# A change to a kernel

A Trainium2 kernel in Tile. Each change is traced through the code before it is run; then its result is given, and at the end why.

## The inputs

From the reference program:

~~~python
D_MODEL = 2048
BATCH = 1
SEQ = 256
DEPTH = 2
N_MIXERS = 2
N_ATTN = (DEPTH + 1) // 2
N_HGRN = DEPTH // 2
ATTN_HEAD_DIM = 64
ATTN_HEADS = D_MODEL // ATTN_HEAD_DIM
ATTN_KV_HEADS = ATTN_HEADS // 8
ATTN_GROUP = ATTN_HEADS // ATTN_KV_HEADS
WINDOW = 128
BLOCK = 128
ATTN_Q_DIM = ATTN_HEADS * ATTN_HEAD_DIM
ATTN_KV_DIM = ATTN_KV_HEADS * ATTN_HEAD_DIM
ATTN_IN_DIM = ATTN_Q_DIM + 2 * ATTN_KV_DIM
ATTN_SCALE = 1.0 / math.sqrt(ATTN_HEAD_DIM)
HGRN_EXPAND = 128
HGRN_HEADS = D_MODEL // HGRN_EXPAND
HGRN_DK = HGRN_EXPAND
HGRN_DV = D_MODEL // HGRN_HEADS
HGRN_FDIM = HGRN_HEADS * HGRN_DK
HGRN_IDIM = HGRN_HEADS * HGRN_DV
HGRN_IN_DIM = 2 * HGRN_FDIM + 2 * HGRN_IDIM
HGRN_SCALE = 1.0 / math.sqrt(HGRN_DK)
CHUNK = 64
D_FF = 4 * D_MODEL
N_MOD = 6
EPS = 1e-6
kernel_name = "hybrid_swa_hgrn2_block"
_first_inputs = setup_inputs
_narrow_inputs = setup_inputs
~~~

The reference program's inputs, by name, type and shape:

~~~text
x: float32 [1, 256, 2048]
c: float32 [1, 2048]
mod_w: float32 [2, 2048, 12288]
mod_b: float32 [2, 12288]
norm_mix: float32 [2, 2048]
norm_mlp: float32 [2, 2048]
attn_w_in: float32 [1, 2048, 2560]
attn_w_out: float32 [1, 2048, 2048]
attn_q_gain: float32 [1, 64]
attn_k_gain: float32 [1, 64]
attn_sinks: float32 [1, 32]
hgrn_w_in: float32 [1, 2048, 8192]
hgrn_w_out: float32 [1, 2048, 2048]
hgrn_o_gain: float32 [1, 16, 128]
hgrn_lb_logits: float32 [2, 2048]
mlp_w1: float32 [2, 2048, 8192]
mlp_w2: float32 [2, 8192, 2048]
~~~

## The kernel

This version passes the check below. Parts that the changes do not touch are left out, as marked.

~~~python
from contextlib import ExitStack
import concourse.bass as bass
import concourse.tile as tile
from concourse import mybir
from concourse._compat import with_exitstack
F32 = mybir.dt.float32
F32R = mybir.dt.float32r
I32 = mybir.dt.int32
AF = mybir.ActivationFunctionType
ALU = mybir.AluOpType
AX = mybir.AxisListType
P = 128
T = 256
D = 2048
KB = 16
F = 8192
NCHUNK = F // D
EPS = 1e-6
HEADS = 32
HD = 64
NQ = 16
HG = 16
NRAW = 5
LAG = 2
GA = 12
DT = 3
DV = 1
UN = 3
NB = 4
NW = 5
NCST = 553
class Queue:
    def __init__(self, tc, engine, last, pin):
        self.tc, self.engine, self.last, self.pin = tc, engine, last, pin
    def __getattr__(self, name):
        fn = getattr(self.engine, name)
        def call(*args, **kw):
            r = fn(*args, **kw)
            if self.pin and self.last:
                self.tc.add_manual_dep(
                    r.ins, self.last[-1],
                    mybir.DependencyInfo(mybir.DependencyClass.NoSync, mybir.DependencyReason.DATA),
                    reason="issue order")
            self.last[:] = [r.ins.name]
            return r
        return call
@with_exitstack
def trunk(ctx, tc, a, out):
    nc = tc.nc
    dve, act, sp, pool_q = nc.vector, nc.scalar, nc.sync, nc.gpsimd
    last = []
    pe, pep = Queue(tc, nc.tensor, last, False), Queue(tc, nc.tensor, last, True)
    const = ctx.enter_context(tc.tile_pool(name="const", bufs=1))
    wpool = ctx.enter_context(tc.tile_pool(name="wpool", bufs=NW))
    xpool = ctx.enter_context(tc.tile_pool(name="xpool", bufs=1))
    tmp = ctx.enter_context(tc.tile_pool(name="tmp", bufs=2))
    psum = ctx.enter_context(tc.tile_pool(name="psum", bufs=1, space=bass.MemoryType.PSUM))
    cst = const.tile([P, NCST], F32, tag="cst", name="cst")
    sp.dma_start(out=cst, in_=a["cst"])
    cond = const.tile([P, D], F32, tag="cond", name="cond")
    xt = [xpool.tile([P, 4, T], F32, tag=f"x{k}", name=f"x{k}") for k in range(4)]
    X = [xt[k // 4][:, k % 4, :] for k in range(KB)]
    col = iter(range(0, NCST))
    def part(n):
        c = next(col)
        for _ in range(n - 1):
            next(col)
        return cst[:, c:c + n]
# ... lines 69 to 76 left out
    ones = const.tile([P, P], F32, tag="ones", name="ones")
    dve.memset(ones, 1.0)
    epsc = const.tile([P, 1], F32, tag="epsc", name="epsc")
    dve.memset(epsc, EPS)
    mods = const.tile([P, 2, 96], F32, tag="mods", name="mods")
    cth = const.tile([P, KB], F32, tag="cth", name="cth")
# ... lines 83 to 85 left out
    for i in range(4):
        cd = tmp.tile([P, 4, P], F32, tag="w", name="cd", bufs=3)
        for j in range(4):
            dve.tensor_scalar(out=cd[:, j, :], in0=ident, scalar1=ccol[:, 4 * i + j:4 * i + j + 1],
                              scalar2=None, op0=ALU.mult)
        cb = psum.tile([P, 2 * T], F32, tag="mm", name="cb", bufs=3)
        pe.matmul(cb, lhsT=ones, rhs=cd, start=True, stop=True)
        act.copy(out=cond[:, i * 2 * T:(i + 1) * 2 * T], in_=cb)
    lb = const.tile([P, HG], F32, tag="lb", name="lb")
    om = const.tile([P, HG], F32, tag="om", name="om")
# ... lines 96 to 107 left out
    def rsqrt(v, y, t, b):
        dve.tensor_scalar(out=y.bitcast(I32), in0=v.bitcast(I32), scalar1=-0.5,
                          scalar2=float(0x5F3759DF), op0=ALU.mult, op1=ALU.add)
        dve.tensor_scalar(out=b, in0=v, scalar1=-0.5, scalar2=None, op0=ALU.mult)
        for _ in range(3):
            dve.tensor_tensor(out=t, in0=y, in1=y, op=ALU.mult)
            dve.tensor_tensor(out=t, in0=t, in1=b, op=ALU.mult)
            dve.scalar_tensor_tensor(out=y, in0=t, scalar=1.5, in1=y, op0=ALU.add, op1=ALU.mult)
    seq = []
    wpos = []
    def put(items, mod_items=(), per=None):
        mod_items = list(mod_items)
        n = len(items)
        done = 0
        for i, it in enumerate(items):
            want = -(-len(mod_items) * (i + 1) // n) if per is None else min(len(mod_items), per(i))
            while done < want:
                seq.append(mod_items[done])
                done += 1
            wpos.append(len(seq))
            seq.append(("w", len(wpos) - 1, it))
        seq.extend(mod_items[done:])
    def mods_of(l, which, k0=0, n=KB):
        return [("m", l, which * 16 + j) for j in range(k0, k0 + n)]
    def two(l, w1, w2, k0, n):
        return [e for p in zip(mods_of(l, w1, k0, n), mods_of(l, w2, k0, n)) for e in p]
    def gsets(sets_, base):
        return [("g", l, w * 16 + k, q, a["mod_g"][base + s, q])
                for s, (l, w, k) in enumerate(sets_) for q in range(4)]
    SH1, SC1, G1, SH2, SC2, G2 = range(6)
    KH = KB // 2
    seq += two(0, SC1, SH1, 0, KH)
    put([a["ain"][0, i] for i in range(10)], two(0, SC1, SH1, KH, KH), per=lambda i: (3 * i) // 2)
    put([a["ain"][1, i] for i in range(10)],
        gsets([(0, G1, 4 * s) for s in range(4)], 0), per=lambda i: 4 * ((i + 1) // 2) if i < 9 else 16)
    put([a["aout"][n] for n in range(16)],
        gsets([(0, w, k) for k in (0, 4) for w in (SC2, SH2)], 4) + two(0, SC2, SH2, KH, KH),
        per=lambda i: GA if i < 2 else GA + (i - 1) * (32 - GA) // 14)
    put([a["m1h"][0, i] for i in range(8)])
    put([a["m1h"][1, i] for i in range(8)])
    rest = []
    for c in range(NCHUNK):
        if c > 0:
            rest += [a["mlp1a"][(c - 1) * 16 + n] for n in range(16)]
        rest += [a["mlp2"][0, n * NCHUNK + c] for n in range(16)]
    put(rest, mods_of(0, G2) + two(1, SC1, SH1, 0, KB) + mods_of(1, G1))
    put([a["hin"][i] for i in range(64)], two(1, SC2, SH2, 0, KB))
    put([a["hout"][n] for n in range(16)])
    rest = []
    for c in range(NCHUNK):
        rest += [a["mlp1b"][c * 16 + n] for n in range(16)]
        rest += [a["mlp2"][1, n * NCHUNK + c] for n in range(16)]
    put(rest, mods_of(1, G2), per=lambda i: i // 4 + 1)
    raws = {}
    st = {"load": 0, "prep": 0, "w": 0}
    W = {}
    ready = set()
    def load_to(p):
        while st["load"] <= p and st["load"] < len(seq):
            e = seq[st["load"]]
            r = wpool.tile([P, D], F32, tag="raw", name="raw", bufs=NRAW)
            sp.dma_start(out=r, in_=a["mod_w"][e[1], e[2]] if e[0] == "m" else e[-1])
            raws[st["load"]] = r
            st["load"] += 1
    load_to(1)
    for k in range(4):
        sp.dma_start(out=xt[k], in_=a["x"][k])
    def prep_one():
        p = st["prep"]
        load_to(p)
        e = seq[p]
        r = raws.pop(p)
        if e[0] == "m":
            dve.tensor_tensor_reduce(out=r, in0=r, in1=cond, scale=1.0, scalar=0.0,
                                     op0=ALU.mult, op1=ALU.add,
                                     accum_out=mods[:, e[1], e[2]:e[2] + 1])
        elif e[0] == "g":
            gemv(*e[1:4], r)
        else:
            W[e[1]] = []
            for i in range(2):
                part = r[:, i * (D // 2):(i + 1) * (D // 2)]
                wh = wpool.tile([P, D // 2], F32R, tag="wh", name="wh")
                wl = wpool.tile([P, D // 2], F32R, tag="wl", name="wl")
                act.copy(out=wh, in_=part)
                dve.tensor_tensor(out=wl, in0=part, in1=wh.bitcast(F32), op=ALU.subtract)
                W[e[1]].append((wh, wl))
        st["prep"] += 1
        if e[0] == "m":
            ready.add(e[1:])
        load_to(p + NRAW)
    def gemv(l, col, q, r):
        if q == 0:
            st["gv"] = mmtile()
        gv = st["gv"]
        for k in range(4):
            pe.matmul(gv[32 * k:32 * k + 32, :], lhsT=cst[:, 4 * q + k:4 * q + k + 32],
                      rhs=r[:, k * 2 * T:(k + 1) * 2 * T], start=(q == 0), stop=(q == 3))
        if q == 3:
            row = wt(2 * T)
            act.copy(out=row, in_=gv)
            def fin():
                tp = psum.tile([P, 4, P], F32, tag="sm", name="gt", bufs=1)
                for j in range(4):
                    pep.transpose(tp[:, j, :], row[:, j * P:(j + 1) * P], ident)
                dve.tensor_reduce(out=mods[:, l, col:col + 4],
                                  in_=tp.rearrange("p j (g c) -> p j g c", c=32)[:, :, :, 0],
                                  axis=AX.X, op=ALU.add)
                ready.update((l, col + j) for j in range(4))
            fin()
    def prep_mods(l, which, upto=KB):
        while any((l, which * 16 + k) not in ready for k in range(upto)):
            if any(e[0] == "m" and e[1:] == (l, which * 16 + k) or e[0] == "g" and e[1] == l
                   and 0 <= which * 16 + k - e[2] < 4
                   for k in range(upto) for e in seq[st["prep"]:]):
                prep_one()
            else:
                hook()
    class Feed:
        def __init__(self, l, half, rbs):
            self.a, self.k, self.H = (l, half, rbs), 0, []
        def poll(self, upto=KB):
            l, half, rbs = self.a
            while self.k < upto and all((l, w * 16 + self.k + j) in ready for j in range(2)
                                        for w in ((SH1, SC1) if half == 0 else (SH2, SC2))):
                mod_prep(l, half, self.k, 2)
                for j in range(2):
                    self.H.append(make_h(l, half, rbs, self.k + j, 0))
                self.k += 2
        def need(self, upto):
            while self.k < upto:
                l, half, _ = self.a
                sh, sc = (SH1, SC1) if half == 0 else (SH2, SC2)
                prep_mods(l, sh, self.k + 2)
                prep_mods(l, sc, self.k + 2)
                self.poll(upto)
    def ahead(extra):
        w = min(st["w"] + extra, len(wpos) - 1)
        while st["prep"] <= wpos[w]:
            prep_one()
    bg = []
    bgst = {"slot": 0, "n": 0}
    def later(delay, fn):
        bg.append((bgst["slot"] + delay, bgst["n"], fn))
        bgst["n"] += 1
        bg.sort(key=lambda e: (e[0], e[1]))
    def hook():
        bgst["slot"] += 1
        while bg and bg[0][0] <= bgst["slot"]:
            bg.pop(0)[2]()
    def flush():
        while bg:
            hook()
    def mmtile():
        return psum.tile([P, 2 * T], F32, tag="mm", name="mm", bufs=3)
    def wtile(key, kb):
        wh, wl = W[key][kb // KH]
        c = slice((kb % KH) * P, (kb % KH + 1) * P)
        return wh[:, c], wl[:, c]
    def mm_std(op, evac, count=1, fold=False):
        keys = list(range(st["w"], st["w"] + count))
        ahead(count - 1)
        pss = [mmtile() for _ in keys]
        for kb in range(KB):
            while op[kb] is None:
                hook()
            for i, key in enumerate(keys):
                wh, wl = wtile(key, kb)
                if fold:
                    three(pss[i][:, :T], wh, wl, op[kb], kb == 0, kb == KB - 1)
                else:
                    pe.matmul(pss[i], lhsT=wh, rhs=op[kb][:, :2 * T], start=(kb == 0), stop=False)
                    pe.matmul(pss[i][:, :T], lhsT=wl, rhs=op[kb][:, :T], start=False,
                              stop=(kb == KB - 1))
                if (kb * count + i) % 4 == 3:
                    hook()
        for i, key in enumerate(keys):
            evac(pss[i])
            W.pop(key)
        st["w"] += count
        ahead(LAG - 1)
    def three(ps, wh, wl, o, first, last):
        pe.matmul(ps, lhsT=wh, rhs=o[:, :T], start=first, stop=False)
        pe.matmul(ps, lhsT=wh, rhs=o[:, T:2 * T], start=False, stop=False)
        pe.matmul(ps, lhsT=wl, rhs=o[:, :T], start=False, stop=last)
    def mm_u(op, evac):
        key = st["w"]
        ahead(0)
        ps = mmtile()
        for kb in range(KB):
            wh, wl = wtile(key, kb)
            u = op[kb]
            pe.matmul(ps[:, :T + 2], lhsT=wh, rhs=u[:, :T + 2], start=(kb == 0), stop=False)
            pe.matmul(ps[:, :T], lhsT=wh, rhs=u[:, T + 2:], start=False, stop=False)
            pe.matmul(ps[:, :T + 2], lhsT=wl, rhs=u[:, :T + 2], start=False, stop=(kb == KB - 1))
            if kb % 4 == 3:
                hook()
        sc = tmp.tile([P, 1], F32, tag="swc", name="swc", bufs=4)
        dve.tensor_reduce(out=sc, in_=ps[:, T:T + 2], axis=AX.X, op=ALU.add)
        evac(ps[:, :T], sc)
        W.pop(key)
        st["w"] += 1
        ahead(LAG - 1)
    def mm_half(op, half, evac):
        key = st["w"]
        ahead(0)
        ps = mmtile()
        for u in range(2):
            wh, wl = W[key][u]
            for k in range(KH):
                three(ps[:, u * T:(u + 1) * T], wh[:, k * P:(k + 1) * P], wl[:, k * P:(k + 1) * P],
                      op[half * KH + k], k == 0, k == KH - 1)
                if k % 4 == 3:
                    hook()
        evac(ps)
        W.pop(key)
        st["w"] += 1
        ahead(LAG - 1)
    def mm_v(op, half, ps, first, last):
        key = st["w"]
        ahead(0)
        for k in range(KH):
            wh, wl = W[key][k // 4]
            c = slice((k % 4) * T, (k % 4 + 1) * T)
            o = op[half * KH + k]
            for b in range(2):
                f = first and k == 0 and b == 0
                hs = slice(b * P, (b + 1) * P)
                ls = slice(T + b * P, T + (b + 1) * P)
                d = ps[:, b * T:(b + 1) * T]
                pe.matmul(d, lhsT=o[:, hs], rhs=wh[:, c], start=f, stop=False)
                pe.matmul(d, lhsT=o[:, ls], rhs=wh[:, c], start=False, stop=False)
                pe.matmul(d, lhsT=o[:, hs], rhs=wl[:, c], start=False,
                          stop=(last and k == KH - 1 and b == 1))
            if k % 2 == 1:
                hook()
        W.pop(key)
        st["w"] += 1
    def wt(cols=T, name="w"):
        return tmp.tile([P, cols], F32, tag="w", name=name, bufs=3)
    def total(ps, out_t):
        t = wt()
        act.copy(out=t, in_=ps[:, T:])
        dve.tensor_tensor(out=out_t, in0=ps[:, :T], in1=t, op=ALU.add)
    def hilo(opt, src_t):
        act.copy(out=opt[:, :T], in_=src_t)
        dve.tensor_tensor(out=opt[:, T:2 * T], in0=src_t, in1=opt[:, :T].bitcast(F32), op=ALU.subtract)
    nstate = {}
    def norm_add(kb):
        sq = wt()
        act.activation(out=sq, in_=X[kb], func=AF.Square)
        if kb == 0:
            nstate["ss"] = psum.tile([P, T], F32, tag="pv", name="ss", bufs=1)
        g = slice((kb % 4) * 32, (kb % 4 + 1) * 32)
        pe.matmul(nstate["ss"][g, :], lhsT=ones[:, :32], rhs=sq, start=(kb < 4), stop=(kb >= 12))
        if kb == KB - 1:
            nstate["sc"] = wt()
            act.copy(out=nstate["sc"], in_=nstate["ss"])
    def norm_rstd():
        ss = psum.tile([P, 2], F32, tag="sm", name="sst", bufs=1)
        for b in range(2):
            pe.matmul(ss[:, b:b + 1], lhsT=nstate["sc"][:, b * P:(b + 1) * P], rhs=quad,
                      start=True, stop=True)
        sm = tmp.tile([P, 8], F32, tag="nsm", name="nsm")
        dve.tensor_scalar(out=sm[:, 0:2], in0=ss, scalar1=1.0 / D, scalar2=EPS,
                          op0=ALU.mult, op1=ALU.add)
        rsqrt(sm[:, 0:2], sm[:, 2:4], sm[:, 4:6], sm[:, 6:8])
        dg = tmp.tile([P, T], F32, tag="dg", name="dg", bufs=1)
        for b in range(2):
            dve.tensor_scalar(out=dg[:, b * P:(b + 1) * P], in0=ident, scalar1=sm[:, 2 + b:3 + b],
                              scalar2=None, op0=ALU.mult)
        nstate["dg"] = dg
    def norm_bcast():
        rb = psum.tile([P, T], F32, tag="sm", name="rb", bufs=1)
        pe.matmul(rb, lhsT=ones, rhs=nstate["dg"], start=True, stop=True)
        rbs = tmp.tile([P, T], F32, tag="rbs", name="rbs", bufs=1)
        act.copy(out=rbs, in_=rb)
        return rbs
    def norm_finish():
        norm_rstd()
        return norm_bcast()
    gsc = const.tile([P, 4, KB], F32, tag="gsc", name="gsc")
    def mod_bias(l, which, k0=0, n=KB):
        s = mods[:, l, which * 16 + k0: which * 16 + k0 + n]
        dve.tensor_tensor(out=s, in0=s, in1=modb[:, l, which * 16 + k0: which * 16 + k0 + n],
                          op=ALU.add)
    def mod_prep(l, half, k0=0, n=KB):
        sh, sc = (SH1, SC1) if half == 0 else (SH2, SC2)
        mod_bias(l, sh, k0, n)
        mod_bias(l, sc, k0, n)
        g = l * 2 + half
        dve.scalar_tensor_tensor(out=gsc[:, g, k0:k0 + n],
                                 in0=mods[:, l, sc * 16 + k0: sc * 16 + k0 + n], scalar=1.0,
                                 in1=gains[:, g, k0:k0 + n], op0=ALU.add, op1=ALU.mult)
    def make_h(l, half, rbs, kb, s):
        sh = SH1 if half == 0 else SH2
        g = l * 2 + half
        t = tmp.tile([P, T], F32, tag="ht", name="ht", bufs=2)
        dve.scalar_tensor_tensor(out=t, in0=X[kb], scalar=gsc[:, g, kb:kb + 1], in1=rbs,
                                 op0=ALU.mult, op1=ALU.mult)
        shc = mods[:, l, sh * 16 + kb: sh * 16 + kb + 1]
        h = optile(sets[s], kb)
        act.activation(out=h[:, :T], in_=t, func=AF.Identity, bias=shc)
        dve.scalar_tensor_tensor(out=h[:, T:2 * T], in0=t, scalar=shc, in1=h[:, :T].bitcast(F32),
                                 op0=ALU.add, op1=ALU.subtract)
        return h
    sets = ["h", "o"]
    def optile(s, kb, dt=F32R):
        return xpool.tile([P, 2 * T + 2], dt, tag=f"{s}{kb}", name=f"{s}{kb}")
    def make_u(l, half, kb):
        g = gsc[:, l * 2 + half, kb:kb + 1]
        u = optile(sets[0], kb)
        act.activation(out=u[:, :T], in_=X[kb], func=AF.Copy, scale=g)
        act.copy(out=u[:, T:T + 2], in_=ustate["sw"][:, kb, :].bitcast(F32))
        dve.scalar_tensor_tensor(out=u[:, T + 2:], in0=X[kb], scalar=g, in1=u[:, :T].bitcast(F32),
                                 op0=ALU.mult, op1=ALU.subtract)
        return u
    def start_u(l, half):
        sh = SH1 if half == 0 else SH2
        c = mods[:, l, sh * 16: sh * 16 + KB]
        sw = tmp.tile([P, KB, 2], F32R, tag="sw", name="swt", bufs=1)
        act.copy(out=sw[:, :, 0], in_=c)
        dve.tensor_tensor(out=sw[:, :, 1], in0=c, in1=sw[:, :, 0].bitcast(F32), op=ALU.subtract)
        ustate["sw"] = sw
        ustate["next"] = (l, half)
        ustate["U"] = [None] * KB
    def resid(l, which, n, ps):
        dve.scalar_tensor_tensor(out=X[n], in0=ps[:, :T], scalar=mods[:, l, which * 16 + n: which * 16 + n + 1],
                                 in1=X[n], op0=ALU.mult, op1=ALU.add)
    def evac_res(l, which, n):
        def f(ps):
            resid(l, which, n, ps)
            finish_x(n)
        return f
    ustate = {"U": None, "next": None}
    def finish_x(n):
        if ustate["next"] is not None:
            ustate["U"][n] = make_u(*ustate["next"], n)
        if n < KB - 1:
            later(2, lambda: norm_add(n))
        elif ustate["next"] is None:
            norm_add(n)
    for k in range(KB):
        norm_add(k)
    rbs = norm_finish()
    feed = Feed(0, 0, rbs)
    feed.need(KH)
    H = feed.H
    ahead(LAG - 1)
    O = [None] * KB
    with tc.tile_pool(name="attn", bufs=2) as ap:
        dist = ap.tile([P, T], F32, tag="dist", name="dist", bufs=1)
        pool_q.dma_start(out=dist, in_=a["dist"])
        kz = [ap.tile([P, 2, T], F32, tag=f"kz{g}", name=f"kz{g}", bufs=1) for g in range(4)]
        for t in kz:
            dve.memset(t, 0.0)
        vnat = ap.tile([P, 2, T], F32, tag="vnat", name="vnat", bufs=1)
        kqs = ap.tile([P, 1], F32, tag="kqs", name="kqs", bufs=1)
        dve.scalar_tensor_tensor(out=kqs, in0=kq[:, 0:1], scalar=HD ** -0.5, in1=kq[:, 1:2],
                                 op0=ALU.mult, op1=ALU.mult)
        sl = [slice(hh * HD, (hh + 1) * HD) for hh in range(2)]
        cut = [slice(0, P), slice(P, 384)]
        qts = {}
        rq = {}
        nsink = sink
        dve.tensor_scalar(out=nsink, in0=sink, scalar1=-1.0, scalar2=None, op0=ALU.mult)
        def flat(t):
            return t.rearrange("p a b -> p (a b)")
        def head_rstd(sqs, mul):
            ss = psum.tile([P, T], F32, tag="sm", name="ssq", bufs=1)
            for u, sq in enumerate(sqs):
                pep.matmul(ss[32 * u:32 * u + 32, :], lhsT=sel, rhs=sq, start=True, stop=True)
            n = 32 * len(sqs)
            sc = wt()
            act.copy(out=sc[:n], in_=ss[:n])
            box = {}
            def fin():
                tp = psum.tile([P, 2, P], F32, tag="sm", name="sst", bufs=1)
                for b in range(2):
                    pep.transpose(tp[:, b, :n], sc[:n, b * P:(b + 1) * P], ident[:n, :n])
                v = ap.tile([P, 4, 8], F32, tag="qw", name="qw", bufs=2)
# ... lines 489 to 498 left out
        def evac_k(ps, part):
            ks = ap.tile([P, 2 * T], F32, tag="qt", name="ks", bufs=3)
            dve.tensor_tensor(out=ks, in0=ps, in1=part, op=ALU.add)
            sq = wt(2 * T)
            act.activation(out=sq, in_=ks, func=AF.Square)
            def f1():
                fin = head_rstd([sq[:, u * T:(u + 1) * T] for u in range(2)], inv)
                later(1, lambda: f2(fin))
            def f2(fin):
                r = fin()
                rx = wt(2 * T)
                dve.tensor_copy(out=rx.rearrange("p (c d) -> p c d", d=HD),
                                in_=r[:, :8].unsqueeze(2).to_broadcast([P, 8, HD]))
                later(1, lambda: f3(rx))
            def f3(rx):
                rb = psum.tile([P, 2 * T], F32, tag="sm", name="rbk", bufs=1)
                for i in range(4):
                    pep.matmul(rb[:, i * P:(i + 1) * P], lhsT=rx[:, i * P:(i + 1) * P], rhs=ident,
                              start=True, stop=True)
                kn = ap.tile([P, 2, T], F32, tag="qt", name="kn", bufs=3)
                dve.scalar_tensor_tensor(out=flat(kn), in0=ks, scalar=kqs[:, 0:1], in1=rb,
                                         op0=ALU.mult, op1=ALU.mult)
                for g in range(4):
                    j, hh = divmod(g, 2)
                    act.copy(out=kz[g][sl[hh], hh, :], in_=kn[sl[hh], j, :])
                    pool_q.dma_start(out=kz[g][sl[1 - hh], 1 - hh, :], in_=kn[sl[hh], j, :])
            later(1, f1)
        def evac_q(i, ps, part):
            qt = ap.tile([P, 2 * T], F32, tag="qt", name="qt", bufs=3)
            dve.tensor_tensor(out=qt, in0=ps, in1=part, op=ALU.add)
            sq = wt(2 * T)
            act.activation(out=sq, in_=qt, func=AF.Square)
            for u in range(2):
                qts[2 * i + u] = qt[:, u * T:(u + 1) * T]
            sqs = [sq[:, u * T:(u + 1) * T] for u in range(2)]
            def f1():
                fin = head_rstd(sqs, slope2[:, 4 * i:4 * i + 4])
                later(1, lambda: f2(fin))
            def f2(fin):
                rq[i] = fin()
                for j in range(2):
                    later(1 + 2 * j, lambda n=2 * i + j: pair(n))
            later(1, f1)
        def pair(n):
            g, r = n // 4, n % 2
            qt = qts.pop(n)
            S1 = psum.tile([P, 2, T], F32, tag="sA", name="S1", bufs=2)
            S0 = psum.tile([P, 2, P], F32, tag="sA", name="S0", bufs=2)
            pep.matmul(S0, lhsT=qt[:, :P], rhs=kz[g][:, :, :P], start=True, stop=True)
            pep.matmul(S1, lhsT=qt[:, P:], rhs=kz[g], start=True, stop=True)
            Ss = [S0, S1]
            sm = ap.tile([P, 5, 4], F32, tag="asm", name="asm", bufs=2)
            m, nm, es, l, ri = (sm[:, i, :] for i in range(5))
            L = ap.tile([P, 2, 384], F32, tag="L", name="L", bufs=2)
            Ls = [L[:, hh, :] for hh in range(2)]
            for hh in range(2):
                for b in range(2):
                    c = 4 * r + 2 * b + hh
                    dve.scalar_tensor_tensor(out=Ls[hh][:, cut[b]], in0=Ss[b][:, hh, :],
                                             scalar=rq[n // 2][:, c:c + 1], in1=dist[:, P * (1 - b):],
                                             op0=ALU.mult, op1=ALU.add)
            for b in range(2):
                dve.tensor_reduce(out=m.rearrange("p (h b) -> p h b", b=2)[:, :, b],
                                  in_=L[:, :, cut[b]], axis=AX.X, op=ALU.max)
            def heads(t):
                return t.rearrange("p (h b) -> p h b", b=2)
            def per_head(t):
                return t[:, 2 * n:2 * n + 2].unsqueeze(2).to_broadcast([P, 2, 2])
            dve.tensor_tensor(out=heads(nm), in0=heads(m), in1=per_head(nslope), op=ALU.mult)
            dve.tensor_tensor(out=heads(nm), in0=heads(nm), in1=per_head(nsink), op=ALU.min)
            dve.tensor_tensor(out=heads(es), in0=heads(nm), in1=per_head(nsink), op=ALU.subtract)
            act.activation(out=es, in_=es, func=AF.Exp)
            for hh in range(2):
                for b in range(2):
                    i = 2 * hh + b
                    act.activation(out=Ls[hh][:, cut[b]], in_=Ls[hh][:, cut[b]], func=AF.Exp,
                                   scale=2.0 ** (-8.0 * (2 * n + hh + 1) / HEADS),
                                   bias=nm[:, i:i + 1], accum_out=l[:, i:i + 1])
            dve.tensor_tensor(out=l, in0=l, in1=es, op=ALU.add)
            dve.reciprocal(out=ri, in_=l)
            for hh in range(2):
                for b in range(2):
                    i = 2 * hh + b
                    if b == 0:
                        act.activation(out=Ls[hh][:, cut[b]], in_=Ls[hh][:, cut[b]], func=AF.Copy,
                                       scale=ri[:, i:i + 1])
                    else:
                        dve.tensor_scalar(out=Ls[hh][:, cut[b]], in0=Ls[hh][:, cut[b]],
                                          scalar1=ri[:, i:i + 1], scalar2=None, op0=ALU.mult)
            later(DT, lambda: pair_t(n, Ls))
        def pair_t(n, Ls):
            PTs = []
            for hh in range(2):
                pt = psum.tile([P, 384], F32, tag="pt", name="pt", bufs=1)
                for i in range(3):
                    pep.transpose(pt[:, i * P:(i + 1) * P], Ls[hh][:, i * P:(i + 1) * P], ident)
                PT = tmp.tile([P, 384], F32, tag="ht", name="PT", bufs=2)
                act.copy(out=PT, in_=pt)
                PTs.append(PT)
            later(DV, lambda: pair_v(n, PTs))
        def pair_v(n, PTs):
            g = n // 4
            pv = psum.tile([P, T], F32, tag="pv", name="pv", bufs=1)
            vc = slice(g * HD, (g + 1) * HD)
            for hh in range(2):
                pep.matmul(pv[sl[hh], :], lhsT=vnat[:, 0, vc], rhs=PTs[hh][:, :T],
                          start=True, stop=False)
            for hh in range(2):
                pep.matmul(pv[sl[hh], P:], lhsT=vnat[:, 1, vc], rhs=PTs[hh][:, T:],
                          start=False, stop=True)
            o = optile("o", n)
            hilo(o, pv)
            O[n] = o
        parts = []
        for p in range(10):
            part = optile("o", p if p < 6 else p + 6, F32)[:, :2 * T]
            parts.append(part)
            if p == 1:
                ps = mmtile()
                mm_v(H, 0, ps, True, True)
                act.copy(out=part, in_=ps)
                ahead(LAG - 1)
                feed.poll()
            else:
                mm_half(H, 0, lambda ps: act.copy(out=part, in_=ps))
                feed.poll()
        feed.need(KB)
        ahead(LAG - 1)
        for p in range(10):
            if p == 0:
                mm_half(H, 1, lambda ps: evac_k(ps, parts[0]))
            elif p == 1:
                ps = mmtile()
                mm_v(H, 1, ps, True, True)
                dve.tensor_tensor(out=flat(vnat), in0=ps, in1=parts[1], op=ALU.add)
                ahead(LAG - 1)
            else:
                mm_half(H, 1, lambda ps: evac_q(p - 2, ps, parts[p]))
        first_out = {}
        def ev0(j):
            def f(ps):
                if j == 0:
                    mod_bias(0, G1)
                evac_res(0, G1, j)(ps)
            return f
        cnt = iter(range(2))
        mm_std(O, lambda ps: ev0(next(cnt))(ps), count=2, fold=True)
        flush()
    for n in range(2, KB):
        mm_std(O, evac_res(0, G1, n), fold=True)
    flush()
    def mlp_layer(l, H, last):
        mp_name = f"mlp{l}"
        with tc.tile_pool(name=mp_name, bufs=1) as mp:
            acc2 = [None] * 8
            acc = [None] * KB
            def acc_tile(n):
                if n % 2 == 0:
                    acc2[n // 2] = mp.tile([P, 2 * T], F32, tag=f"acc{n // 2}", name=f"acc{n // 2}")
                acc[n] = acc2[n // 2][:, (n % 2) * T:(n % 2 + 1) * T]
            def relu2(A, n, t):
                dve.scalar_tensor_tensor(out=t, in0=t, scalar=0.0, in1=t, op0=ALU.max, op1=ALU.mult)
                A[n] = optile(sets[1], n)
                hilo(A[n], t)
            def evac1(A, n):
                def f(ps):
                    t = wt()
                    total(ps, t)
                    relu2(A, n, t)
                return f
            def evac2(c, n):
                def f(ps):
                    if c == 0:
                        acc_tile(n)
                        total(ps, acc[n])
                        return
                    t = wt()
                    act.copy(out=t, in_=ps[:, T:])
                    dve.tensor_tensor(out=acc[n], in0=acc[n], in1=t, op=ALU.add)
                    dve.tensor_tensor(out=acc[n], in0=ps[:, :T], in1=acc[n], op=ALU.add)
                    if c == NCHUNK - 1:
                        dve.scalar_tensor_tensor(
                            out=X[n], in0=acc[n], scalar=mods[:, l, G2 * 16 + n: G2 * 16 + n + 1],
                            in1=X[n], op0=ALU.mult, op1=ALU.add)
                        if last:
                            act.dma_start(out=out[n], in_=X[n])
                        else:
                            finish_x(n)
                return f
            for c in range(NCHUNK):
                A = [None] * KB
                n0 = 0
                if c == 0 and l == 0:
                    rbs = norm_finish()
                    feed = Feed(0, 1, rbs)
                    feed.need(KH)
                    H = feed.H
                    ahead(LAG - 1)
                    parts = []
                    for p in range(8):
                        part = mp.tile([P, 2 * T], F32, tag=f"acc{p}", name=f"part{p}")
# ... lines 700 to 705 left out
                        def ev(ps):
                            t2 = wt(2 * T)
                            dve.tensor_tensor(out=t2, in0=ps, in1=parts[p], op=ALU.add)
                            for u in range(2):
                                relu2(A, 2 * p + u, t2[:, u * T:(u + 1) * T])
                        mm_half(H, 1, ev)
                    n0 = 16
                elif c == 0:
                    H, n0 = start_phase(l, 1, UN,
                                        lambda i: mp.tile([P, T], F32, tag=f"ud{i}", name=f"ud{i}"),
# ... lines 716 to 735 left out
    def start_phase(l, half, count, alloc, sink):
        U = ustate["U"]
        ustate["next"] = None
        sets.reverse()
        H, done, box = [], [], {}
        def more_h(n):
            for k in range(len(H), min(KB, n)):
                H.append(make_h(l, half, box["rbs"], k, 0))
        def s2():
            box["rbs"] = norm_bcast()
        def s1():
            norm_rstd()
            later(NB, s2)
        def s0():
            norm_add(KB - 1)
            later(1, s1)
        later(1, s0)
        def evac():
            while done:
                i, ps, sc = done.pop(0)
                t = alloc(i)
                dve.tensor_tensor(out=t, in0=ps, in1=box["rbs"], op=ALU.mult)
                dve.tensor_scalar(out=t, in0=t, scalar1=sc, scalar2=None, op0=ALU.add)
                sink(i, t)
# ... lines 760 to 768 left out
    hp = hpool.enter_context(tc.tile_pool(name="hgrn", bufs=1))
    cmask = hp.tile([P, T], I32, tag="cmask", name="cmask")
    pool_q.dma_start(out=cmask, in_=a["cmask"])
    at = [hp.tile([P, T], F32, tag=f"at{i}", name=f"at{i}") for i in range(2)]
    aps = [psum.tile([P, T], F32, tag="sA", name="A", bufs=2) for _ in range(2)]
    for t in at + aps:
        dve.memset(t, 0.0)
    O = [None] * KB
    fk, gts, vns, cur = {}, {}, {}, {}
    def htile(name, bufs=1, cols=T):
        return hp.tile([P, cols], F32, tag=name, name=name, bufs=bufs)
    def c4(t):
        return t.rearrange("p (c s) -> p c s", s=64)
    def c2(t):
        return t.rearrange("p (c s) -> p c s", s=P)
    def f_tile(h):
        if h % 2 == 0:
            cur["fl"] = htile("fl", 2, 2 * T)
            cur["kk"] = htile("kk", 2, 2 * T)
        c = slice((h % 2) * T, (h % 2 + 1) * T)
        fk[h] = (cur["fl"][:, c], cur["kk"][:, c])
        return fk[h][0]
    def g_tile(h):
        gts[h] = htile("g", 3)
        return gts[h]
# ... lines 794 to 807 left out
    def evac_g(h):
        g = gts[h]
        th = wt()
        act.activation(out=th, in_=g, func=AF.Tanh, scale=0.5)
        dve.scalar_tensor_tensor(out=g, in0=th, scalar=1.0, in1=g, op0=ALU.add, op1=ALU.mult)
        dve.tensor_scalar(out=g, in0=g, scalar1=0.5, scalar2=ogain[:, h:h + 1],
                          op0=ALU.mult, op1=ALU.mult)
    def evac_hq(h, ps):
# ... lines 816 to 822 left out
        bp = tmp.tile([P, T], F32, tag="dg", name="bp", bufs=1)
        bx = tmp.tile([P, T], F32, tag="ht", name="bx", bufs=2)
# ... lines 825 to 845 left out
    def stage1(h, qa, ka, bx, kd, qb):
        A = aps[h % 2]
        tp = psum.tile([P, P], F32, tag="pt", name="tp", bufs=1)
# ... lines 849 to 862 left out
    def stage2(h, kt, qb):
        vn = vns[h // 2]
        vc = slice((h % 2) * P, (h % 2 + 1) * P)
        up = psum.tile([P, P], F32, tag="pt", name="up", bufs=1)
        pep.matmul(up, lhsT=kt, rhs=vn[:, 0, vc], start=True, stop=True)
        S = htile("S", 1, P)
        act.copy(out=S, in_=up)
        on = psum.tile([P, 2, P], F32, tag="pv", name="on", bufs=1)
        A = at[h % 2]
# ... lines 872 to 875 left out
    def stage3(h, on, qb, S):
        pep.matmul(on[:, 1, :], lhsT=qb, rhs=S, start=False, stop=True)
        sm = tmp.tile([P, 8], F32, tag="hsm", name="hsm", bufs=2)
        ob = tmp.tile([P, T], F32, tag="rbs", name="ob", bufs=1)
# ... lines 880 to 889 left out
    def stage4(h, ob):
        ot = psum.tile([P, T], F32, tag="sm", name="ot", bufs=1)
        for b in range(2):
            pep.transpose(ot[:, b * P:(b + 1) * P], ob[:, b * P:(b + 1) * P], ident)
        g = gts.pop(h)
        dve.tensor_tensor(out=g, in0=ot, in1=g, op=ALU.mult)
        O[h] = optile(sets[1], h)
        hilo(O[h], g)
    def evac_fg(r, h, ps):
        if r < 2:
            total(ps, f_tile(h))
            evac_f(h)
        else:
            total(ps, g_tile(h))
            evac_g(h)
    H, n0 = start_phase(1, 0, UN, lambda i: f_tile(i) if i < 2 else g_tile(i - 2),
                        lambda i, t: evac_f(i) if i < 2 else evac_g(i - 2))
    for i in range(n0, 64):
        G, r = divmod(i, 8)
        if r < 2:
            mm_std(H, lambda ps: evac_fg(0, 2 * G + r, ps))
        elif r in (2, 6):
            mm_std(H, lambda ps: evac_fg(2, 2 * G + (r - 2) // 4, ps))
        elif r == 3:
            ps = mmtile()
            mm_v(H, 0, ps, True, False)
            ahead(LAG - 1)
        elif r == 4:
            mm_v(H, 1, ps, False, True)
            vn = hp.tile([P, 2, T], F32, tag="vn", name="vn", bufs=2)
            act.copy(out=vn.rearrange("p a b -> p (a b)"), in_=ps)
            vns[G] = vn
            ahead(LAG - 1)
        else:
            mm_std(H, lambda ps: evac_hq(2 * G + (r - 5) // 2, ps))
    mod_bias(1, G1)
    prep_mods(1, SH2)
    prep_mods(1, SC2)
    mod_prep(1, 1)
    start_u(1, 1)
    cnt = iter(range(2))
    mm_std(O, lambda ps: evac_res(1, G1, next(cnt))(ps), count=2, fold=True)
    flush()
    hpool.close()
    for n in range(2, KB):
        mm_std(O, evac_res(1, G1, n), fold=True)
    flush()
    mlp_layer(1, None, True)
def layout(inputs):
    import numpy as np
    def units(w, nk):
        k, n = w.shape
        u = w.reshape(nk, KB, P, n // P, P).transpose(3, 0, 2, 1, 4)
        return np.ascontiguousarray(u.reshape((n // P) * nk, P, D))
    f = np.float32
    i = {k: np.asarray(v) for k, v in inputs.items()}
    r = {}
    r["x"] = np.ascontiguousarray(i["x"][0].T.reshape(4, 4, P, T).transpose(0, 2, 1, 3))
    def gset(col):
        g = i["mod_w"][0][:, col * P:(col + 4) * P].reshape(4, 4, P, 2 * T)
        return g.transpose(0, 2, 1, 3).reshape(4, P, D)
    r["mod_g"] = np.stack([gset(c) for c in (32, 36, 40, 44, 64, 48, 68, 52)])
    r["mod_w"] = np.ascontiguousarray(i["mod_w"].transpose(0, 2, 1).reshape(2, 96, P, D))
    gs = np.stack([i["norm_mix"][0], i["norm_mlp"][0], i["norm_mix"][1], i["norm_mlp"][1]])
    def halves(u):
        n = u.shape[0]
        v = u.reshape(n // 2, 2, P, 2, D // 2).transpose(3, 0, 2, 1, 4)
        return np.ascontiguousarray(v.reshape(2, n // 2, P, D))
    def vpairs(w):
        v = w.reshape(2, KB // 2, P, w.shape[1] // T, T).transpose(3, 0, 2, 1, 4)
        return np.ascontiguousarray(v.reshape(-1, 2, P, D))
    win = i["attn_w_in"][0]
    kp = halves(units(win[:, D:D + T], 1))
    qp = halves(units(win[:, :D], 1))
    vp = vpairs(win[:, D + T:]).transpose(1, 0, 2, 3)
    r["ain"] = np.concatenate([kp, vp, qp], 1)
    r["aout"] = units(i["attn_w_out"][0], 1)
    hu = units(i["hgrn_w_in"][0], 1)
    hv = vpairs(i["hgrn_w_in"][0][:, 2 * D:3 * D])
    hs = []
    for h in range(0, HG, 2):
        hs += [hu[16 + h], hu[17 + h], hu[48 + h], hv[h // 2, 0], hv[h // 2, 1], hu[h],
               hu[49 + h], hu[h + 1]]
    r["hin"] = np.stack(hs)
    r["hout"] = units(i["hgrn_w_out"][0], 1)
    m1 = units(i["mlp_w1"][0], 1)
    r["m1h"] = halves(m1[:16])
    r["mlp1a"] = np.ascontiguousarray(m1[16:])
    r["mlp1b"] = units(i["mlp_w1"][1], 1)
    r["mlp2"] = np.stack([units(i["mlp_w2"][l], NCHUNK) for l in range(2)])
    kg, qg = i["attn_k_gain"][0], i["attn_q_gain"][0]
    sel = np.zeros((P, 2), f)
    sel[:HD, 0] = 1
    sel[HD:, 1] = 1
    slope = 2.0 ** (-8.0 * np.arange(1, HEADS + 1) / HEADS)
    rows = np.concatenate([i["attn_sinks"][0], (-slope).astype(f), (slope * slope / HD).astype(f),
                           np.full(4, 1.0 / HD, f)])
    cst = [i["c"].reshape(KB, P).T, np.eye(P, dtype=f), sel,
           (np.arange(P) % 32 == 0).astype(f).reshape(P, 1),
           np.stack([np.concatenate([kg, kg]), np.concatenate([qg, qg])], 1),
           i["hgrn_o_gain"][0].T,
           np.broadcast_to(rows, (P, rows.size)),
           i["hgrn_lb_logits"].reshape(2, HG, P).transpose(2, 0, 1).reshape(P, 2 * HG),
           gs.reshape(4, KB, P).transpose(2, 0, 1).reshape(P, 4 * KB),
           i["mod_b"].reshape(2, 96, P).transpose(2, 0, 1).reshape(P, 192)]
    r["cst"] = np.concatenate(cst, 1)
    q = np.arange(P)[:, None]
    s = np.arange(P)[None, :]
    ok = s <= q
    cur = np.where(ok, -(q - s), -3e38)
    prev = np.where(s > q, -(q + P - s), -3e38)
    r["dist"] = np.concatenate([prev, cur], 1).astype(f)
    cm = np.arange(P)[:, None] <= np.arange(P)[None, :]
    r["cmask"] = np.concatenate([cm, cm], 1).astype(np.int32)
    return r
def kernel(**inputs):
# ... lines 1006 to 1008 left out
    r = layout(inputs)
    nc = bacc.Bacc("TRN2", target_bir_lowering=False, num_devices=1)
    arrays, a = {}, {}
    for name, v in r.items():
        key = f"in_{name}_dram"
        arrays[key] = v
        a[name] = nc.dram_tensor(key, v.shape, mybir.dt.from_np(v.dtype), kind="ExternalInput").ap()
    out = nc.dram_tensor("out_dram", (KB, P, T), F32, kind="ExternalOutput").ap()
    with tile.TileContext(nc) as tc:
        trunk(tc, a, out)
    res = run_bass_kernel_spmd(nc, [arrays], core_ids=[0])
    o = np.asarray(res.results[0]["out_dram"]).reshape(D, T)
    return np.ascontiguousarray(o.T).reshape(1, T, D)
~~~

## The check

Each version is built for the chip and then run in the instruction-level simulator with its race detector on. The run must end, and the outputs must be finite and agree with the reference within bounds. A version can fail by a data race, a semaphore race, a deadlock, NaN or inf, wrong values, a read of memory that it has not written, or a refusal by the build. The simulator fills memory that was never written with NaN and refuses most reads of bytes that still belong to an earlier tile. Tile gives a tile its slot at its first write; tiles of one tag take their slots in the order in which the code first writes them, while other ready work may be reordered; a deadlock over slots is found when the kernel is built.

## Change 1, to the kernel above

~~~diff
--- before.py
+++ after.py
@@ -29,6 +29,7 @@
 NB = 4
 NW = 5
 NCST = 553
+HK = 0
 class Queue:
     def __init__(self, tc, engine, last, pin):
         self.tc, self.engine, self.last, self.pin = tc, engine, last, pin
@@ -137,9 +138,10 @@
     SH1, SC1, G1, SH2, SC2, G2 = range(6)
     KH = KB // 2
     seq += two(0, SC1, SH1, 0, KH)
-    put([a["ain"][0, i] for i in range(10)], two(0, SC1, SH1, KH, KH), per=lambda i: (3 * i) // 2)
-    put([a["ain"][1, i] for i in range(10)],
-        gsets([(0, G1, 4 * s) for s in range(4)], 0), per=lambda i: 4 * ((i + 1) // 2) if i < 9 else 16)
+    put([a["ain"][i] for i in range(10)], two(0, SC1, SH1, KH, 4), per=lambda i: i - 1)
+    put([a["ainq"][0, i] for i in range(5)], two(0, SC1, SH1, KH + 4, 4), per=lambda i: 2 * i)
+    put([a["ainq"][1, i] for i in range(5)], gsets([(0, G1, 4 * s) for s in range(4)], 0),
+        per=lambda i: (0, 4, 8, 12, 16)[i])
     put([a["aout"][n] for n in range(16)],
         gsets([(0, w, k) for k in (0, 4) for w in (SC2, SH2)], 4) + two(0, SC2, SH2, KH, KH),
         per=lambda i: GA if i < 2 else GA + (i - 1) * (32 - GA) // 14)
@@ -323,22 +325,42 @@
         W.pop(key)
         st["w"] += 1
         ahead(LAG - 1)
+    def mm_quarter(op, k0, natural, evacs):
+        key = st["w"]
+        ahead(0)
+        for j in range(2):
+            ps = mmtile()
+            wh, wl = W[key][j]
+            if natural[j]:
+                for k in range(4):
+                    v_step(ps, wh, wl, k, op[k0 + k], k == 0, k == 3)
+                    if k % 2 == 1:
+                        hook()
+            else:
+                for u in range(2):
+                    for k in range(4):
+                        c = slice((4 * u + k) * P, (4 * u + k + 1) * P)
+                        three(ps[:, u * T:(u + 1) * T], wh[:, c], wl[:, c], op[k0 + k], k == 0, k == 3)
+                    hook()
+            evacs[j](ps)
+        W.pop(key)
+        st["w"] += 1
+        ahead(LAG - 1)
+    def v_step(ps, wh, wl, k, o, first, last):
+        c = slice(k * T, (k + 1) * T)
+        for b in range(2):
+            hs = slice(b * P, (b + 1) * P)
+            ls = slice(T + b * P, T + (b + 1) * P)
+            d = ps[:, b * T:(b + 1) * T]
+            pe.matmul(d, lhsT=o[:, hs], rhs=wh[:, c], start=(first and b == 0), stop=False)
+            pe.matmul(d, lhsT=o[:, ls], rhs=wh[:, c], start=False, stop=False)
+            pe.matmul(d, lhsT=o[:, hs], rhs=wl[:, c], start=False, stop=(last and b == 1))
     def mm_v(op, half, ps, first, last):
         key = st["w"]
         ahead(0)
         for k in range(KH):
             wh, wl = W[key][k // 4]
-            c = slice((k % 4) * T, (k % 4 + 1) * T)
-            o = op[half * KH + k]
-            for b in range(2):
-                f = first and k == 0 and b == 0
-                hs = slice(b * P, (b + 1) * P)
-                ls = slice(T + b * P, T + (b + 1) * P)
-                d = ps[:, b * T:(b + 1) * T]
-                pe.matmul(d, lhsT=o[:, hs], rhs=wh[:, c], start=f, stop=False)
-                pe.matmul(d, lhsT=o[:, ls], rhs=wh[:, c], start=False, stop=False)
-                pe.matmul(d, lhsT=o[:, hs], rhs=wl[:, c], start=False,
-                          stop=(last and k == KH - 1 and b == 1))
+            v_step(ps, wh, wl, k % 4, op[half * KH + k], first and k == 0, last and k == KH - 1)
             if k % 2 == 1:
                 hook()
         W.pop(key)
@@ -622,18 +644,28 @@
             else:
                 mm_half(H, 0, lambda ps: act.copy(out=part, in_=ps))
                 feed.poll()
-        feed.need(KB)
-        ahead(LAG - 1)
-        for p in range(10):
-            if p == 0:
-                mm_half(H, 1, lambda ps: evac_k(ps, parts[0]))
-            elif p == 1:
-                ps = mmtile()
-                mm_v(H, 1, ps, True, True)
-                dve.tensor_tensor(out=flat(vnat), in0=ps, in1=parts[1], op=ALU.add)
-                ahead(LAG - 1)
-            else:
-                mm_half(H, 1, lambda ps: evac_q(p - 2, ps, parts[p]))
+        def add_part(p):
+            def f(ps):
+                dve.tensor_tensor(out=parts[p], in0=ps, in1=parts[p], op=ALU.add)
+            return f
+        def done_part(p):
+            def f(ps):
+                if p == 0:
+                    evac_k(ps, parts[0])
+                elif p == 1:
+                    dve.tensor_tensor(out=flat(vnat), in0=ps, in1=parts[1], op=ALU.add)
+                else:
+                    evac_q(p - 2, ps, parts[p])
+            return f
+        for s_, fin_part in enumerate((add_part, done_part)):
+            k0 = KH + 4 * s_
+            feed.need(k0 + 4)
+            ahead(LAG - 1)
+            for e in range(5):
+                mm_quarter(H, k0, (False, e == 0), (fin_part(2 * e), fin_part(2 * e + 1)))
+                feed.poll()
+                for _ in range(HK if s_ == 1 else 0):
+                    hook()
         first_out = {}
         def ev0(j):
             def f(ps):
@@ -959,10 +991,15 @@
         v = w.reshape(2, KB // 2, P, w.shape[1] // T, T).transpose(3, 0, 2, 1, 4)
         return np.ascontiguousarray(v.reshape(-1, 2, P, D))
     win = i["attn_w_in"][0]
-    kp = halves(units(win[:, D:D + T], 1))
-    qp = halves(units(win[:, :D], 1))
-    vp = vpairs(win[:, D + T:]).transpose(1, 0, 2, 3)
-    r["ain"] = np.concatenate([kp, vp, qp], 1)
+    ku, qu, wv = units(win[:, D:D + T], 1), units(win[:, :D], 1), win[:, D + T:]
+    vp = vpairs(wv).transpose(1, 0, 2, 3)
+    r["ain"] = np.concatenate([halves(ku)[0], vp[0], halves(qu)[0]], 0)
+    def quarter(k0):
+        c = slice(k0 * P, (k0 + 4) * P)
+        kv = [*ku[:, :, c], wv[k0 * P:(k0 + 4) * P].reshape(4, P, T).transpose(1, 0, 2).reshape(P, 4 * T)]
+        q = qu[:, :, c].reshape(4, 4, P, 4 * P).transpose(0, 2, 1, 3).reshape(4, P, D)
+        return np.concatenate([np.concatenate(kv, 1)[None], q], 0)
+    r["ainq"] = np.stack([quarter(8), quarter(12)])
     r["aout"] = units(i["attn_w_out"][0], 1)
     hu = units(i["hgrn_w_in"][0], 1)
     hv = vpairs(i["hgrn_w_in"][0][:, 2 * D:3 * D])
~~~

### Trace

1. Hunks in order.
- `HK = 0`: a hook count for the last pass.
- `put` lines: `ain` becomes 10 flat units, and `ainq` adds 2x5 units. The mod and gemv items are re-spaced.
- `mm_quarter`, `v_step`, `mm_v`: tag `mm` (3 slots, one bank each), `W[key]`, and hooks.
- Attention loop: the second half of K becomes two passes of five units. They touch `parts` (tags `o*`), `vnat`, `evac_k` and `evac_q`.
- `layout`: `ain` and `ainq` arrays.

2. Layout. `ku` is [2,128,2048]. Its slice `[:, :, c]` is [2,128,512], so `kv` has 512+512+1024 = 2048 columns. `q` reshapes [16,128,512] to [4,128,2048] with four units side by side. `quarter` therefore gives [5,128,2048] and `ainq` is [2,5,128,2048]. `ain` is 1+1+8 = 10 units. All shapes agree with the `[P, D]` raw tile.

3. Weight columns. `c = slice((4 * u + k) * P, ...)` inside a 1024-column half takes unit 2j+u, block k. For e=1, j=1 that gives q units 2 and 3. `done_part(3)` calls `evac_q(1)`, whose tiles are 2 and 3. For e=4, j=1 they are 14 and 15, and `evac_q(7)` matches. V at e=0, j=1 reads `k * T`, matching the 4x256 columns. Indices close.

4. PSUM flags. In `mm_quarter`, u=0 finishes its k=3 matmul before u=1 starts with `start=True` in the same bank. The Trainium skill's page on PSUM says that a first matmul clears the bits of the bank and not the data. u=0 adds nothing afterwards, so its sum stands. In `v_step` only b=0 starts; b=1 finds clear bits and overwrites. Sound.

5. Weight order. The first pass consumes 10 keys, then 5 and 5, as `put` lists them. Mod items for blocks 8..11 precede unit 9's end or follow from `seq.extend`. Blocks 12..15 are in the next `put`, and `feed.need(k0 + 4)` preps what is missing. The gemv sets put with `a["ainq"][1, i]` come four items together before a weight, so one `gv` of theirs is filled and copied within one `ahead`. Its inner lines issue PE work at once.

6. Partial sums. `add_part` reads and writes `parts[p]` in F32 on VectorE with one PSUM input, which is legal. `parts` were written in pass one by `act.copy`. `optile("o", n)` takes o0 only at `pair_v(0)`, after `parts[0]` was read. Closed.

7. Hook density. `mm_half` called `hook()` four times per part. `mm_quarter` calls it twice per part, and `HK` adds none. Can the delayed work still fit slots of `L` (2), `sA` (2), `ht` (2) and `pt` (1)? Counting hooks from the start of the last pass: `evac_k` is at 2, with f1, f2 and f3 at 3, 4 and 5. `evac_q(i)` comes at 6+2i. Its f1 is at 7+2i, f2 at 8+2i, `pair(2i)` at 9+2i and `pair(2i+1)` at 11+2i. `pair_t` follows three hooks after its pair, `pair_v` one after that.

8. Code order of the hooks, sorted by slot and then by `bgst["n"]`:
- 9: pair(0), f1(1)
- 11: pair(1), pair(2), f1(2)
- 12: pair_t(0), f2(2)
- 13: pair(3), pair_v(0), pair(4), f1(3)
- 14: pair_t(1), pair_t(2), f2(3)
- 15: pair(5), pair_v(1), pair_v(2), pair(6), f1(4)

`pair(5)` was queued by f2(2) at hook 12, and `pair_v(1)` by `pair_t(1)` at hook 14. So at 15 `pair(5)` runs first.

9. Trip at hook 11. `pair(2)` needs a third `L`; the first is free only after `pair_t(0)` at 12. Is that fatal? Between them the PE stream contains plain `pe.matmul` calls of the quarter, which are not pinned. `pair_t(0)` is pinned only to the last of those. It can issue while the write of `L` waits, so this one resolves.

10. Trip at hook 13. `pair(3)` may write S0 and S1 once `pair(2)` has read its own. Its `L` waits for `pair_t(1)`. `pair(4)`'s S matmuls wait behind that. `pair_v(0)` comes in code before `pair(4)`, so it is pinned only behind `pair(3)` and frees both `ht` slots. At 14 `pair_t(1)` is again pinned behind a plain quarter matmul. It runs, fills both `ht` slots with its two `PT`, and frees its `L`. `pair(3)` and then `pair(4)`'s S matmuls proceed. This resolves as well.

11. `pair_t(2)` at hook 14. `PT = tmp.tile(... tag="ht", bufs=2)` needs a slot, but both hold `pair_t(1)`'s `PT`. Their last readers are `pair_v(1)`'s matmuls at 15. The copy for hh=0 waits, so `pt` (one slot) stays held and the hh=1 transposes wait too. `L` of `pair(2)` is not released.

12. `pair(4)`'s `L` is the fifth. The two slots belong to `pair(2)` and `pair(3)`. The first waits for `pair_t(2)`. `pair_t(3)` is queued for 16, and its `pt` tile comes after `pair_t(2)`'s in tag order. So the VectorE reads of `pair(4)`'s S0 and S1, which write that `L`, cannot run, and both `sA` slots stay held.

13. `pair(5)` at hook 15 needs an `sA` slot for `pep.matmul(S0, ...)`, so it waits for `pair(4)`'s S. Next in code is `pep.matmul(pv[sl[hh], :], ...)` of `pair_v(1)`. `Queue.call` adds a dependency on `self.last[-1]`, which is `pair(5)`'s S1 matmul; no plain matmul lies between them. The circle is:
- pair_v(1) waits for pair(5)'s S1 by the pin
- pair(5)'s S matmuls wait for pair(4)'s `sA` slots
- those wait for pair(4)'s write of `L`
- that waits for pair_t(2)
- that waits for the `ht` slots read by pair_v(1)

Reordering other ready work does not remove any edge.

14. Does the unprinted part alter this? `fin` and `head_rstd` are partly left out. They could only add waits, and they do not release `L`, `ht` or `sA` tiles of these pairs. With the earlier four hooks per part, pairs came two hooks apart. Each `pair_t` and `pair_v` then preceded the next claim on their slots: pair at 3, 5, 7, 9 against pair_t at 6, 8 and pair_v at 7, 9.

15. Other slots: `qt` holds three, live from evac to +5, and the fourth comes at +6, so it fits in code order. The remaining data paths closed in steps 2 to 6. The one fault is the slot cycle of step 13. It is independent of timing because it rests on tag order and pinned issue order, so the build should report a deadlock before any value is computed.

Verdict before the run: it deadlocks (chance of passing: 6 in 100).

### Result

The version deadlocked.

~~~text
DeadlockException: Deadlock detected!
Tile pt_2013 (needed by I-2014, InstMatmult from kernel.py::39) is waiting for a slot of tag 'pt' (without tag= or offset=, a tile's tag is its name) of pool 'psum' (bufs=1); all of that tag's slots are held by pt_2007.
Tile PT_2011 (needed by I-2012, InstTensorCopy from kernel.py::618) is waiting for a slot of tag 'ht' of pool 'tmp' (bufs=2); all of that tag's slots are held by PT_1999, PT_2005.
Tile L_1957 (needed by I-1958, InstTensorScalarPtr from kernel.py::579) is waiting for a slot of tag 'L' (without tag= or offset=, a tile's tag is its name) of pool 'attn' (bufs=2); all of that tag's slots are held by L_1791, L_1923.
Tile S0_2054 (needed by I-2055, InstMatmult from kernel.py::39) is waiting for a slot of tag 'sA' of pool 'psum' (bufs=2); all of that tag's slots are held by S0_1953, S1_1952.
Tile qt_2179 (needed by I-2180, InstTensorTensor from kernel.py::550) is waiting for a slot of tag 'qt' (without tag= or offset=, a tile's tag is its name) of pool 'attn' (bufs=3); all of that tag's slots are held by qt_1743, qt_1858, qt_2036.
Tile mm_2249 (needed by I-2250, InstMatmult from kernel.py::39) is waiting for a slot of tag 'mm' (without tag= or offset=, a tile's tag is its name) of pool 'psum' (bufs=3); all of that tag's slots are held by mm_2040, mm_2183, mm_2216.
Tile raw_2260 (needed by I-2261, InstDMACopy from kernel.py::171) is waiting for a slot of tag 'raw' (without tag= or offset=, a tile's tag is its name) of pool 'wpool' (bufs=5); all of that tag's slots are held by raw_2214, raw_2221, raw_2227, raw_2233, raw_2254.
Tile wh_2582 (needed by I-2584, InstTensorCopy from kernel.py::194) is waiting for a slot of tag 'wh' (without tag= or offset=, a tile's tag is its name) of pool 'wpool' (bufs=5); all of that tag's slots are held by wh_1895, wh_1899, wh_2282, wh_2286, wh_2578.
If the tiles on a line above must be live at the same time, raise bufs= for their tag or give some of them another tag.
[cut]
~~~

## Trying a fix

Step 13's circle: PT_2011 waits on ht, L_1957 on L, S0_2054 on sA held by S0_1953 and S1_1952; the message is cut. Both `mm_quarter` branches must hook four times per part, spread out; raising `HK` would only bunch hooks after both evacuations.

~~~diff
--- before.py
+++ after.py
@@ -335,6 +335,5 @@
                 for k in range(4):
                     v_step(ps, wh, wl, k, op[k0 + k], k == 0, k == 3)
-                    if k % 2 == 1:
-                        hook()
+                    hook()
             else:
                 for u in range(2):
@@ -342,5 +341,6 @@
                         c = slice((4 * u + k) * P, (4 * u + k + 1) * P)
                         three(ps[:, u * T:(u + 1) * T], wh[:, c], wl[:, c], op[k0 + k], k == 0, k == 3)
-                    hook()
+                        if k % 2 == 1:
+                            hook()
             evacs[j](ps)
         W.pop(key)
~~~

Evacuations are again four hooks apart, so pairs come every two hooks and each `pair_v` precedes the `pair_t` that needs its `ht` slots, as in the passing kernel. In the first quarter pass `bg` is empty, so extra hooks do nothing there. Gemv work now arrives once per two parts; its `w`, `sm` and `mm` tiles are still released in code order. The unprinted rest of `fin` and values never yet computed are the remaining risk. Chance of passing: 88 in 100.

The patched version passed the check.

The run confirms that four spread hooks per part clear the deadlock with values in bounds, though not on a chip; neither hunk ran alone. It cures the fault, keeps the quarter passes and gives up the thinner hooks; `HK` stays at 0. "must" is too strong: holding later pairs back could also serve. "once per two parts" held before the change too, and misses the three sets that `GA` puts before `aout`'s first unit.

## Why change 1 failed

The deciding rule comes from the code: `Queue.call` pins each call made through `pep` to the TensorE call traced just before it, so a pinned matmul that frees a slot must not be traced, with only pinned calls between, behind one that waits for that slot directly or through other tiles. The order from `later` decides this. Before the change, four hooks per part protected the same pair code: each `pair_v` was traced one hook before the next `pair_t`.

On a chip. The build stops while the instructions are being ordered, so no program exists and nothing reaches a chip.

The trace in hindsight. The forecast was right, by the right cause. Step 13 decided it, on the hook counts of steps 7 and 8, which hold when recounted. The message bears out the slot waits of steps 11 to 13; the pin is read from the code. The waiting `qt`, `mm`, `raw` and `wh` tiles fit as consequences: qt_1743 is likely the tile that `pair(5)` still needs. Step 14 rested on left-out lines of `fin` and `head_rstd`; the message shows no tile of theirs in the lines printed. The values, layout and flags of steps 2 to 6 were left open by a build that stopped; the patched version, which adds hooks and leaves that arithmetic as it was, settles them for the simulator.

To carry over. When a change thins the hooks that pace delayed work, recount by slot and queue number how many pairs are open, and check whether a pinned matmul that frees a tile is traced behind one that waits, directly or through other tiles, for what it frees, with no unpinned call between them.
